# A change to a kernel

A Trainium2 kernel in Tile. Each change is traced through the code before it is run; then its result is given, and at the end why.

## The inputs

From the reference program:

~~~python
D_MODEL = 1024
BATCH = 1
SEQ = 512
DEPTH = 2
N_CONV_LAYERS = DEPTH // 2
N_ATTN_LAYERS = DEPTH - N_CONV_LAYERS
N_HEADS = 8
HEAD_DIM = D_MODEL // (2 * N_HEADS)
V_HEAD_DIM = 2 * HEAD_DIM
CONV_WIDTH = 31
FFN_CONV_WIDTH = 3
D_FF = ((8 * D_MODEL // 3 + 255) // 256) * 256
N_BUCKETS = 32
MAX_DISTANCE = 128
MAX_EXACT = N_BUCKETS // 2
Q_BLOCK = 128
EPS = 1e-6
DEPTH_2 = 1
A_HEADS = 8
A_HEAD_DIM = 64
A_WIDTH = A_HEADS * A_HEAD_DIM
IDX_HEADS = 4
IDX_DIM = 64
TOPK_MAX = 256
B_HEADS = 8
B_NOPE_DIM = 64
B_ROPE_DIM = 32
B_QK_DIM = B_NOPE_DIM + B_ROPE_DIM
B_V_DIM = 64
B_WIDTH = B_HEADS * B_V_DIM
Q_LORA = 256
KV_LORA = 128
ROPE_THETA = 10000.0
REL_BUCKETS = 32
REL_MAX_DIST = 128
N_BRANCHES = 2
D_FF_2 = 4 * D_MODEL
NEG_INF = -1e30
IN_SIZES = (A_WIDTH, A_HEAD_DIM, A_HEAD_DIM, IDX_HEADS * IDX_DIM, IDX_DIM, IDX_HEADS,
            Q_LORA, KV_LORA, B_ROPE_DIM, N_BRANCHES * D_MODEL)
D_IN = sum(IN_SIZES)
_drawn_inputs = setup_inputs
def setup_inputs(seed=0):
    out = dict(first_inputs(seed))
    for name, value in second_inputs(seed + 1).items():
        if name != "x":
            out[name + "_2"] = value
    return out
def setup_inputs(seed=0):
    import zlib
    import numpy as np
    out = dict(_drawn_inputs(seed))
    spreads = {}
    factors = {'cm_b1': 4.041,
     'cm_ln_b': 3.046,
     'lam': 3.021,
     'ffn_dwb': 3.052,
     'attn_norm_g_2': 7.311,
     'b_gate_2': 8.0,
     'q_latent_norm_g_2': 8.0,
     'kv_latent_norm_g_2': 8.0,
     'mlp_norm_g_2': 4.028,
     'final_norm_g_2': 2.769}
    for name, (base, spread) in spreads.items():
        noise = np.random.default_rng([zlib.crc32(name.encode()), seed]).standard_normal(out[name].shape)
        drawn = base * np.exp(spread * noise) if base else spread * noise
        out[name] = __import__('jax').numpy.asarray(drawn.astype(out[name].dtype))
    for name, factor in factors.items():
        out[name] = (out[name] * factor).astype(out[name].dtype)
    return out
~~~

## The kernel

This version passes the check below. Parts that the changes do not touch are left out, as marked.

~~~python
from contextlib import ExitStack
import itertools
import math
import concourse.bass as bass
import concourse.tile as tile
from concourse import mybir
from concourse._compat import with_exitstack
F32 = mybir.dt.float32
F32R = mybir.dt.float32r
BF16 = mybir.dt.bfloat16
I32 = mybir.dt.int32
AF = mybir.ActivationFunctionType
# ... lines 13 to 16 left out
S = 512
D = 1024
NT = 4
DFF = 2816
NF = DFF // 128
CW = 31
EPS = 1e-6
NEG = -1e30
SENT = -3.0e38
THR = [0, 1, 2, 3, 4, 5, 6, 7, 8, 9, 10, 11, 12, 13, 14, 15,
       16, 19, 21, 24, 27, 31, 35, 40, 46, 52, 59, 67, 77, 87, 99, 113]
LINIT = 0.8 - 0.6 * math.exp(-0.3 * 1)
PE_TAPS = [7, 9, 3, 6, 21, 14, 18, 22]
POOL_TAPS = [1, 3, 6, 4, 4, 2, 3, 0]
ACT_TAPS = [0, 1, 5, 4, 4, 0, 3, 0]
LO_POOL = (2, 0, 2, 1, 1)
PLAN = (3.55, 3.55, 4.55, 3.05, 1.4, 0.9, 0.25, 1.4, 1.15)
LAG = (2, 3)
LALD = (2, 4)
# ... lines 36 to 41 stand in the diff
DELAY = 12
CONV_MOD = (2, 3)
FFN_MOD = ()
FFN_RATE = 2
TICKS = [2, 3, 2, 2, 1, 1, 1, 1]
INS = ['x', 'mod_w', 'mod_b', 'norm_g', 'cm_b2', 'lam', 'rel_bias', 'positions_2', 'rel_bias_2', 'final_norm_g_2']
class Pair:
    def __init__(self, his, los):
        self.his, self.los = his, los
    def hi(self, k, a=0, b=S):
        return self.his[k // 2][:, k % 2, a:b]
    def lo(self, k, a=0, b=S):
        return self.los[k // 2][:, k % 2, a:b]
class Builder:
    def __init__(self, ctx, tc, t):
        self.tc, self.nc, self.t = tc, tc.nc, t
        E = ctx.enter_context
        self.gp = E(tc.tile_pool(name="g", bufs=48))
        self.cp = E(tc.tile_pool(name="c", bufs=1))
        self.smp = E(tc.tile_pool(name="sm", bufs=24))
        self.pp = E(tc.tile_pool(name="ps", bufs=8, space=PSUM))
        self.dp = E(tc.tile_pool(name="dr", bufs=1, space=DRAM))
        self.uid = 0
        self.pieces = {}
        self.specs, self.aux, _ = piece_list()
        self.n_dma = self.n_split = self.n_got = 0
        self.la, self.ld = 3, 5
# ... lines 69 to 79 left out
    def G(self, shape, dt=F32, n="g"):
        return self.gp.tile(shape, dt, tag="g", name=self.nm(n))
# ... lines 82 to 90 left out
    def _dma(self):
        i = self.n_dma
        key, shape, off = self.specs[i]
# ... lines 94 to 97 left out
    def _split(self):
        i = self.n_split
        while self.n_dma <= i:
# ... lines 101 to 103 left out
        hi, lo = self.G(shape, F32R, n="wh"), self.G(shape, F32R, n="wl")
        if self.hi_dve and i % self.hi_dve == 0:
            self.nc.vector.tensor_copy(hi, raw)
        else:
            self.nc.scalar.copy(hi, raw)
        pool = i % 2 if self.lo_pool == 2 else self.lo_pool
        (self.nc.gpsimd if pool else self.nc.vector).tensor_tensor(out=lo, in0=raw, in1=hi, op=ALU.subtract)
        self.pieces[i] = (hi, lo)
        self.n_split += 1
    def ahead(self, n=None):
        while self.n_split < min(self.n_got + (self.la if n is None else n), len(self.specs)):
            self._split()
        while self.n_dma < min(self.n_got + self.ld, len(self.specs)):
            self._dma()
    def get(self, key):
        i = self.n_got
        assert self.specs[i][0] == key, (self.specs[i][0], key)
        self.n_got += 1
        self.ahead()
        self.tick()
        return self.pieces.pop(i)
    def tick(self, n=None):
        for _ in range(self.bgrate if n is None else n):
            if self.late and self.late[0][1] <= 0:
                try:
                    next(self.late[0][2])
                except StopIteration:
                    self.late.pop(0)
            for e in self.late:
                e[1] -= 1
            while self.bg:
                try:
                    next(self.bg[0][1])
                    break
                except StopIteration:
                    self.bg.pop(0)
    def finish(self, tag):
        while any(b[0] == tag for b in self.bg):
            t, g = self.bg.pop(0)
            for _ in g:
                pass
        while any(e[0] == tag for e in self.late):
            for _ in self.late.pop(0)[2]:
# ... lines 147 to 150 left out
    def rstd(self, ss, n, w=1):
        sd = self.SM(w)
        self.nc.scalar.activation(out=sd, in_=ss, func=AF.Sqrt, scale=1.0 / n, bias=self.eps)
# ... lines 154 to 156 left out
    def mm3(self, ps, lh, ll, rh, rl, start, stop):
        mm = self.nc.tensor.matmul
        mm(ps, lh, rh, start=start, stop=False)
        mm(ps, lh, rl, start=False, stop=False)
        mm(ps, ll, rh, start=False, stop=stop)
    def up_mm(self, ps, w, h, a=0, b=S, nk=8, m=128):
        wh, wl = w
        for k in range(nk):
            self.mm3(ps[:m, a:b], wh[:, k, :m], wl[:, k, :m], h.hi(k, a, b), h.lo(k, a, b), k == 0, k == nk - 1)
    def newpair(self, nk, n="h"):
        return Pair([self.G([128, 2, S], F32R, n=n + "h") for _ in range((nk + 1) // 2)],
                    [self.G([128, 2, S], F32R, n=n + "l") for _ in range((nk + 1) // 2)])
    def mac_pool(self, acc, src, s, first=False, act=False):
        nc, n = self.nc, src.shape[-1]
        p = acc if first else self.G([128, n], n="mp")
        if act:
            nc.scalar.activation(out=p, in_=src, func=AF.Copy, scale=s)
        else:
            nc.gpsimd.tensor_tensor(out=p, in0=src, in1=s.to_broadcast([128, n]), op=ALU.mult)
        if not first:
            nc.gpsimd.tensor_tensor(out=acc, in0=acc, in1=p, op=ALU.add)
    def mod_chunk(self, l, j, kind, g=None, act=None):
# ... lines 179 to 181 left out
        def load(k):
            r = self.G([128, 1024], n="mraw")
            nc.sync.dma_start(out=r, in_=t['mod_w'][l, k * 128:(k + 1) * 128, j * 1024:(j + 1) * 1024])
            raws.append(r)
# ... lines 186 to 200 left out
        self.late.append([f'm{l}{j}', self.delay, self.mod_end(l, j, kind, g, acc, gb if kind == 'bc' else None)])
    def mod_end(self, l, j, kind, g, acc, gb):
        nc = self.nc
        if kind == 'col':
# ... lines 205 to 208 left out
            self.mod[l, j] = self.mod_fin(ps, l, j, g, 0, 8)
        else:
# ... lines 211 to 215 left out
            self.mod[l, j] = gb
        yield
    def mod_fin(self, ps, l, j, g, k0, n, o=None):
# ... lines 219 to 223 left out
        if g is not None:
            nc.vector.scalar_tensor_tensor(out=oo, in0=oo, scalar=1.0, in1=g[:, k0:k0 + n], op0=ALU.add, op1=ALU.mult)
# ... lines 226 to 228 left out
    def rstd2(self, ss):
        nc = self.nc
        nb, sd, r = self.SM(1), self.SM(1), self.SM(1)
        nc.vector.tensor_scalar(out=nb, in0=ss[:, 0:1], scalar1=1.0 / D, scalar2=EPS, op0=ALU.mult, op1=ALU.add)
        nc.scalar.activation(out=sd, in_=ss[:, 1:2], func=AF.Sqrt, scale=1.0 / D, bias=nb)
        nc.vector.reciprocal(out=r, in_=sd)
        return r
    def xr_of(self, tok, spill=True, ss=None):
# ... lines 237 to 251 left out
        for tok in range(NT):
# ... lines 253 to 255 left out
    def transp(self, src, nb=8):
        out = []
        for q in range((nb + 3) // 4):
# ... lines 259 to 262 left out
            out.append(ps)
        return out
    def evac_mod(self, ps, tok, h, A, sh):
        nc = self.nc
        hf = self.G([128, 8, 128], n="hf")
        for k in range(8):
            nc.scalar.activation(out=hf[:, k, :], in_=ps[k // 4][:, k % 4, :], func=AF.Identity,
                                 scale=A[:, k:k + 1], bias=sh[:, k:k + 1])
# ... lines 271 to 277 left out
    def evac_gain(self, ps, tok, h, g):
        hf = self.G([128, 8, 128], n="hf")
        for k in range(8):
            gk = g[:, k:k + 1] if g.shape[1] > 1 else g[:, 0:1]
            self.nc.scalar.activation(out=hf[:, k, :], in_=ps[k // 4][:, k % 4, :], func=AF.Copy, scale=gk)
# ... lines 283 to 290 left out
    def norm_end(self, tok, ps, gb):
        nc = self.nc
        x, y, ss, sx, junk = self.x[tok], self.y0.pop(tok), self.ssn[:, tok, :], self.ssx[:, tok, :], self.junk[:, 0:512]
# ... lines 294 to 297 left out
        for i, yy in enumerate((y, y1)):
            xx = x[:, i * 512:i * 512 + 512]
            nc.vector.scalar_tensor_tensor(out=xx, in0=yy, scalar=r, in1=xx, op0=ALU.mult, op1=ALU.add)
            nc.scalar.activation(out=junk, in_=xx, func=AF.Square, accum_out=sx[:, i:i + 1])
    def down(self, act, nk, key, chain, T, E, tail=4, bias=None, early=False, tokens=None):
        nc = self.nc
        pk = list(range(0, nk, 2))
        def mm(ps, tok, w, k0, n):
            a, b = tok * 128, tok * 128 + 128
            for i in range(n):
                k = k0 + i
                self.mm3(ps, act.hi(k, a, b), act.lo(k, a, b), w[0][:, i, :], w[1][:, i, :],
# ... lines 310 to 316 left out
        ps = [self.PS(n="acc") for _ in range(NT)]
        if tokens:
            la, self.la = self.la, 0
            rate, self.bgrate = self.bgrate, 0
            ws = [self.get((key, 0, k0)) for k0 in pk]
            self.bgrate = rate
            for tok in range(NT):
                tokens(tok)
                self.la = min(la, tok)
# ... lines 326 to 332 left out
        else:
            for k0 in pk:
                w = self.get((key, 0, k0))
# ... lines 336 to 342 left out
        ps = [self.PS(n="acc") for _ in range(NT)]
        head, tl = pk[:-tail], pk[-tail:]
        if head:
            for k0 in head:
                w = self.get((key, 1, k0))
# ... lines 348 to 351 left out
        ws = [(self.get((key, 1, k0)), k0, min(2, nk - k0)) for k0 in tl]
        def part(tok, a, b):
# ... lines 354 to 358 left out
        part(0, 0, n)
        chain[1](0, ps[0])
        part(1, 0, n)
        chain[1](1, ps[1])
        T(0)
        E(0)
        part(2, 0, n)
        chain[1](2, ps[2])
        part(3, 0, n // 2)
        T(1)
        E(1)
        part(3, n // 2, n)
        self.ahead(4)
        chain[1](3, ps[3])
    def down8(self, act, key, chain, T, E, bias=None, pre=None):
        nc = self.nc
        la, self.la = self.la, 0
        rate, self.bgrate = self.bgrate, 0
        ws = [self.get((key, 0, k0)) for k0 in range(0, 8, 2)]
        self.bgrate = rate
        for tok in range(NT):
            if pre:
                while not pre(tok):
                    yield
            a, b = tok * 128, tok * 128 + 128
            ps = []
            for half in range(2):
                p = self.PS(n="acc")
                ps.append(p)
                if bias is not None:
                    for i, bt in enumerate(bias):
                        nc.tensor.matmul(p, self.ones1r, bt[:, half * 512:half * 512 + 512], start=i == 0, stop=False)
                for k in range(8):
                    w = ws[half * 4 + k // 2]
                    self.mm3(p, act.hi(k, a, b), act.lo(k, a, b), w[0][:, k % 2, :], w[1][:, k % 2, :],
                             k == 0 and bias is None, k == 7)
                    if k % 2 and not half and not tok:
                        ws.append(self.get((key, 1, k - 1)))
                    if k == 1 and half == 1 and tok >= 2:
                        self.ahead(min(la, tok - 1))
                    if k == 3 and half == 1:
                        chain[0](tok, ps[0])
                    if k == 5 and half == 1 and tok:
                        T(tok - 1)
                        E(tok - 1)
                    if k < 7:
                        yield
                self.tick(rate)
            chain[1](tok, ps[1])
            if tok == NT - 1:
                self.la = la
                self.ahead()
            yield
    def start_units(self, units, h, T, E, nA=4, first=2):
        ps = []
        for i in range(nA):
            key, m, post = units[i]
            w = self.get(key)
            p = self.PS(n="up")
            ps.append((w, p, m, post))
            self.up_mm(p, w, h, 0, 256, m=m)
            if i == 0 and first == 2:
                T(2)
                E(2)
            if i == (2 if first == 2 else 1):
                T(3)
                E(3)
# ... lines 426 to 429 left out
    def units(self, units, h):
        for key, m, post in units:
            w = self.get(key)
# ... lines 433 to 435 left out
GATE_ORDER = [8, 9, 10, 11, 12, 13, 14, 15, 0, 1, 2, 3, 4, 5, 6, 7]
def piece_list():
    P, lay, aux = [], [], {}
    off = [0]
    def add(key, shape, fn):
        P.append((key, shape, off[0]))
        lay.append(fn)
        off[0] += shape[0] * shape[1] * shape[2]
    def up(key, w, cols, nk=8):
# ... lines 445 to 447 left out
        add(key, [128, nk, sum(n for _, n in cols)], fn)
    def down(key, w, nk):
        for half in range(2):
            for k0 in range(0, nk, 2):
                n = min(2, nk - k0)
                add((key, half, k0), [128, n, 512], lambda i, k0=k0, n=n, half=half: [
                    w(i)[k0 * 128:(k0 + n) * 128, half * 512:half * 512 + 512].reshape(n, 128, 512).transpose(1, 0, 2)])
    W = START_PAIRS * 128
    for k in range(8):
        add(('w1k', k), [128, 1, 2 * W], lambda i, k=k: [
# ... lines 458 to 472 left out
    down('wo', lambda i: i['w_o'][0], 8)
# ... lines 474 to 486 left out
    add('uqr', [128, 2, 256], lambda i: uq(i, 64, 96))
    up(('in', 'aq', 1), wi, [(128, 128)])
    add('ukv', [128, 1, 1024], lambda i: [
        i['w_ukv_2'][0].reshape(128, 8, 128)[:, :, 64 * q:64 * q + 64].reshape(128, 1, 512) for q in range(2)])
    up(('in', 'aq', 2), wi, [(256, 128)])
    add('uqn', [128, 2, 512], lambda i: uq(i, 0, 64))
# ... lines 493 to 510 left out
    for key, shape, o in P[n:]:
        aux[key] = (o, shape)
# ... lines 513 to 533 left out
def layout(inputs):
# ... lines 535 to 537 left out
    for fn in lay:
        v = fn(inputs)
        parts.append(np.ascontiguousarray(v[0] if len(v) == 1 else np.concatenate(v, axis=-1)).reshape(-1))
    d = {n: np.ascontiguousarray(inputs[n]) for n in INS}
    d['w_all'] = np.concatenate(parts)
    d['cols'] = np.ascontiguousarray(np.concatenate([f(inputs).reshape(n, 128).T for _, n, f in COL_VECS], axis=1))
# ... lines 544 to 555 left out
def program(b, t, out, stop):
# ... lines 557 to 560 left out
        for tok in range(NT):
# ... lines 562 to 575 left out
    b.mod = {}
# ... lines 577 to 579 left out
    h = b.newpair(8)
# ... lines 581 to 591 left out
    def m_acc(k0, nk):
        ac = accs[k0] = b.G([128, 2, nk * 128], n="macc")
        for k in range(8):
            for c in (1, 0):
# ... lines 596 to 600 left out
                else:
                    nc.vector.scalar_tensor_tensor(out=ac[:, c, :], in0=w, scalar=b.cact[:, k:k + 1], in1=ac[:, c, :],
                                                   op0=ALU.mult, op1=ALU.add)
# ... lines 604 to 614 left out
        for tok in range(NT):
            nc.tensor.transpose(ps[:, tok, :], xrs[tok][:, k * 128:k * 128 + 128], b.ident)
        return ps
    def h_evac(k, ps):
        p = ps.rearrange("p a c -> p (a c)")
        hf = b.G([128, 512], n="hf")
        nc.scalar.activation(out=h.hi(k), in_=p, func=AF.Identity, scale=A0[:, k:k + 1], bias=sh0[:, k:k + 1])
        nc.scalar.activation(out=hf, in_=p, func=AF.Identity, scale=A0[:, k:k + 1], bias=sh0[:, k:k + 1])
        nc.vector.tensor_sub(h.lo(k), hf, h.hi(k))
# ... lines 624 to 627 left out
    def diags(js):
        for j in js:
            dg[j] = []
            for k in range(PE_TAPS[j]):
                if k % 8 == 0:
                    dg[j].append((b.G([128, 8, 128], F32R, n="dh"), b.G([128, 8, 128], F32R, n="dl")))
                for tt, d in zip((taph, tapl), dg[j][k // 8]):
                    nc.scalar.activation(out=d[:, k % 8, :], in_=b.ident, func=AF.Copy,
                                         scale=tt[:, k * 8 + j:k * 8 + j + 1].bitcast(F32))
# ... lines 637 to 639 left out
    b.la, b.ld, b.lo_pool = 0, 0, True
# ... lines 641 to 643 left out
    for tok in range(NT):
        nc.sync.dma_start(out=b.x[tok], in_=t['x'][0, tok * 128:tok * 128 + 128, :])
    for _ in m_acc(*START_GROUPS[0]):
# ... lines 647 to 659 left out
    def steps(n):
        for _ in range(n):
            next(gemv, None)
    steps(8)
    b.ahead(2)
    acc = [b.PS(n="up") for _ in range(2 * START_PAIRS)]
    b.bg = [(k, b.mod_chunk(*a, act=CONV_MOD)) for k, a in [
        ('m02', (0, 2, 'bc', ng[0, 1])), ('m04', (0, 4, 'col', b.col('n02'))), ('m03', (0, 3, 'col'))]]
    for k in range(8):
        if k < 5:
            b._dma()
        else:
            b.ld = 5
# ... lines 673 to 675 left out
        wh, wl = b.get(('w1k', k))
        n = len(acc)
        def mms(i0, i1):
            for i in range(i0, i1):
                b.mm3(acc[i], wh[:, 0, i * 128:i * 128 + 128], wl[:, 0, i * 128:i * 128 + 128], h.hi(k), h.lo(k),
# ... lines 681 to 692 left out
        else:
            next(ex, None)
            next(ex, None)
# ... lines 696 to 698 left out
    b.la, b.ld, b.lo_pool = 3, 5, False
# ... lines 700 to 702 left out
    for i in range(2):
        b2.append(b.G([1, 1024], F32R, n="b2s"))
    nc.vector.tensor_copy(b2[0], brow)
    nc.vector.tensor_sub(b2[1], brow, b2[0])
    z = [b.G([128, 2, S], n="z") for _ in range(4)]
    u, zp, pz = {}, {}, {}
    def glu(j, pa, pg):
# ... lines 710 to 713 left out
        nc.vector.scalar_tensor_tensor(out=uf[:, CW - 1:], in0=pa, scalar=cb1[:, j:j + 1], in1=sg,
                                       op0=ALU.add, op1=ALU.mult)
# ... lines 716 to 718 left out
    def conv_pe(j):
# ... lines 720 to 722 left out
        for k in range(n):
            dh, dl = dg[j][k // 8]
            b.mm3(zp[j], dh[:, k % 8, :], dl[:, k % 8, :], uh[:, k:k + S], ul[:, k:k + S], k == 0, k == n - 1)
        dg.pop(j)
        k = CW - 1
        pz[j] = b.G([128, 512], n="pz")
        nc.scalar.activation(out=pz[j], in_=uf[:, k:k + S], func=AF.Identity, scale=taps[:, k * 8 + j:k * 8 + j + 1],
                             bias=cdwb[:, j:j + 1])
        k = CW - 2 - POOL_TAPS[j]
        nc.scalar.activation(out=z[j // 2][:, j % 2, :], in_=uf[:, k:k + S], func=AF.Copy, scale=taps[:, k * 8 + j:k * 8 + j + 1])
        for k in range(CW - 1 - POOL_TAPS[j], CW - 1):
            b.mac_pool(pz[j], uf[:, k:k + S], taps[:, k * 8 + j:k * 8 + j + 1], act=k >= CW - 1 - ACT_TAPS[j])
    def conv_dve(j):
# ... lines 736 to 739 left out
        for i, k in enumerate(ks):
            a = pend[i % 2]
            nc.vector.scalar_tensor_tensor(out=a, in0=uf[:, k:k + S], scalar=taps[:, k * 8 + j:k * 8 + j + 1], in1=a,
                                           op0=ALU.mult, op1=ALU.add)
        nc.vector.tensor_add(zz, zz, zp.pop(j))
        nc.vector.tensor_add(zz, zz, pz.pop(j))
        u.pop(j)
# ... lines 747 to 749 left out
    for j in range(8):
        b.tick(TICKS[0])
        next(rb, None)
        if START_PAIRS + j < 8:
            q = START_PAIRS + j
            pa, pg = b.PS(n="up"), b.PS(n="up")
            b.up_mm(pa, b.get(('w1', 'a', q)), h)
            if j == 0:
# ... lines 758 to 760 left out
                for _ in ex:
                    pass
                conv_pe(0)
            b.up_mm(pg, b.get(('w1', 'g', q)), h)
        next(rb, None)
        for _ in range(6):
            next(dgen, None)
# ... lines 768 to 778 left out
    for _ in rb:
        pass
    a_ = b.newpair(8)
# ... lines 782 to 784 left out
    def ln_stat(tok):
# ... lines 786 to 788 left out
        for q in range(2):
# ... lines 790 to 793 left out
            pst[tok].append(p)
# ... lines 795 to 798 left out
    def ln_norm(tok):
# ... lines 800 to 804 left out
        pst.pop(tok)
    def ln_put(tok):
        pb = b.transp(zn.pop(tok))
        hf = b.G([128, 8, 128], n="hf")
        for k in range(8):
            nc.scalar.activation(out=hf[:, k, :], in_=pb[k // 4][:, k % 4, :], func=AF.Silu,
                                 scale=lng[:, k:k + 1], bias=lnb[:, k:k + 1])
# ... lines 812 to 833 left out
    def mk_chain(gb):
        def end(tok, ps):
            b.norm_end(tok, ps, gb())
            xr[tok] = b.xr_of(tok, ss=b.ssx[:, tok, :])
        return (lambda tok, ps: b.norm_half(tok, ps, gb())), end
    def T(tok):
        tp[tok] = b.transp(xr.pop(tok))
    def T_keep(tok):
        tp[tok] = b.transp(xr[tok])
    def ffn(l, fin):
# ... lines 844 to 846 left out
        def conv3(ps, j):
# ... lines 848 to 850 left out
            nc.scalar.activation(out=o, in_=ps, func=AF.Identity, scale=dw[:, 88 + j:89 + j], bias=dwb[:, j:j + 1])
            nc.vector.scalar_tensor_tensor(out=o[:, 1:], in0=ps[:, :S - 1], scalar=dw[:, 44 + j:45 + j], in1=o[:, 1:],
                                           op0=ALU.mult, op1=ALU.add)
            nc.vector.scalar_tensor_tensor(out=o[:, 2:], in0=ps[:, :S - 2], scalar=dw[:, j:j + 1], in1=o[:, 2:],
                                           op0=ALU.mult, op1=ALU.add)
# ... lines 856 to 862 left out
        def post_v(j):
            def f(ps):
                o = conv3(ps, NF + j)
                g = pend.pop(j)
                nc.vector.tensor_mul(o, o, g)
                if j % 2 == 0:
                    inter.his.append(b.G([128, 2, S], F32R, n="ih"))
                    inter.los.append(b.G([128, 2, S], F32R, n="il"))
                nc.scalar.copy(inter.hi(j), o)
                nc.vector.tensor_sub(inter.lo(j), o, inter.hi(j))
            return f
        units = []
        for j in range(NF):
            units.append((('fi', l, 'g', j), 128, post_g(j)))
            units.append((('fi', l, 'v', j), 128, post_v(j)))
        return units, inter
    def run_ffn(l, E, h, bg, rate, chain, T2, E2):
        units, inter = ffn(l, None)
        b.bg += bg
        b.bgrate = rate
        b.start_units(units, h, T, E, first=3)
        b.down(inter, NF, ('fo', l), chain, T2, E2)
    b.bgrate = FFN_RATE
    h = b.newpair(8)
    def E_mod(h, l, ja, js):
        def E(tok):
            if tok == 0:
                b.finish(f'm{l}{ja}')
                b.finish(f'm{l}{js}')
            b.evac_mod(tp.pop(tok), tok, h, b.mod[l, ja], b.mod[l, js])
        return E
    E = E_mod(h, 0, 4, 3)
    b.reload()
    for i, _ in enumerate(b.down8(a_, 'w2', mk_chain(lambda: b.finish('m02') or b.mod[0, 2]), T, E, bias=b2, pre=ln_tok)):
# ... lines 897 to 900 left out
    def lam_gen():
# ... lines 902 to 913 left out
        nc.vector.scalar_tensor_tensor(out=nlam, in0=le[:, 0:1], scalar=-1.0, in1=le[:, 1:2], op0=ALU.mult, op1=ALU.add)
        nc.vector.tensor_scalar(out=nlam, in0=nlam, scalar1=-LINIT, scalar2=None, op0=ALU.add)
# ... lines 916 to 920 left out
    holder = {}
    def E_kv(tok):
        if tok == 0:
            holder['kv'] = b.newpair(8)
        b.evac_gain(tp.pop(tok), tok, holder['kv'], b.col('kvg'))
    run_ffn(0, E, h, mods, FFN_RATE, mk_chain(lambda: b.mod[0, 5]), T_keep, E_kv)
# ... lines 927 to 931 left out
    hkv, hq = holder['kv'], b.newpair(8)
    E_q = E_mod(hq, 1, 1, 0)
    v = [b.G([128, 1024], n="v") for _ in range(NT)]
    for half in range(2):
        la, b.la = b.la, 0
        ws = [b.get(('wv', half, k0)) for k0 in range(0, 8, 2)]
        b.la = la
        for tok in range(NT):
            p = b.PS(n="v")
            a, e = tok * 128, tok * 128 + 128
            for k in range(8):
                w = ws[k // 2]
                b.mm3(p, hkv.hi(k, a, e), hkv.lo(k, a, e), w[0][:, k % 2, :], w[1][:, k % 2, :], k == 0, k == 7)
            nc.vector.tensor_copy(v[tok][:, half * 512:half * 512 + 512], p)
            if half == 0:
                if tok < 2:
                    T_keep(2 + tok)
                    E_kv(2 + tok)
                b.ahead(tok + 1)
            else:
                T(tok)
                E_q(tok)
                b.ahead(tok)
    o = [b.G([128, 1024], n="o") for _ in range(NT)]
    oss = [b.C([128, 8], n="oss") for _ in range(NT)]
    kt, qt, bt = {}, {}, {}
    for q in range(2):
        bts = b.G([128, 4, 256], n="bt")
        a0 = sk1[4 * q:4 * q + 1, 0, 127:128]
# ... lines 961 to 980 stand in the diff
        nf = max(0, n - 256)
        sc = []
        for c in range(2):
            p = b.PS(n="sc")
            nc.tensor.matmul(p[:, :n], qt[hd][c * 64:c * 64 + 64, qb * 128:qb * 128 + 128],
                             kt[hd][c * 64:c * 64 + 64, :n], start=True, stop=True)
            sc.append(p)
        m = b.SM(4)
        nm = b.SM(2)
        rs = b.SM(4)
        pt = b.G([128, 2, 512], n="p")
        bts = bt[hd][:, 128:256] if qb == 0 else bt[hd]
        for c in range(2):
            if nf:
                nc.vector.reduce_max(m[:, c:c + 1], sc[c][:, :nf], axis=AX.X)
            nc.vector.tensor_tensor_reduce(out=pt[:, c, nf:n], in0=sc[c][:, nf:n], in1=bts, scale=1.0,
                                           scalar=m[:, c:c + 1] if nf else -3.0e38, op0=ALU.add, op1=ALU.max,
                                           accum_out=m[:, 2 + c:3 + c])
        nc.vector.tensor_scalar(out=nm, in0=m[:, 2:4], scalar1=-1.0, scalar2=None, op0=ALU.mult)
        for c in range(2):
            if nf:
                nc.scalar.activation(out=pt[:, c, :nf], in_=sc[c][:, :nf], func=AF.Exp, bias=nm[:, c:c + 1],
                                     accum_out=rs[:, c:c + 1])
            nc.scalar.activation(out=pt[:, c, nf:n], in_=pt[:, c, nf:n], func=AF.Exp, bias=nm[:, c:c + 1],
                                 accum_out=rs[:, 2 + c:3 + c])
        ri = b.SM(2)
        def comb():
            tot = rs[:, 2:4]
            if nf:
                nc.vector.tensor_add(tot, rs[:, 0:2], rs[:, 2:4])
            nc.vector.reciprocal(out=ri, in_=tot)
            cf = b.SM(1)
            nc.vector.scalar_tensor_tensor(out=cf, in0=tot[:, 0:1], scalar=ri[:, 1:2], in1=nlam, op0=ALU.mult, op1=ALU.mult)
            nc.vector.scalar_tensor_tensor(out=pt[:, 0, :n], in0=pt[:, 1, :n], scalar=cf, in1=pt[:, 0, :n],
                                           op0=ALU.mult, op1=ALU.add)
        return (pt, comb), ri
    def attn1_t(hd, qb, pc):
        pt = pc[0]
# ... lines 1019 to 1021 left out
        at = b.G([128, 4, 128], n="at")
        nc.scalar.copy(at[:, :qb + 1, :], p[:, :qb + 1, :])
        return at
    def attn1_v(hd, qb, at, ri):
# ... lines 1026 to 1029 left out
        nc.scalar.activation(out=oo, in_=p, func=AF.Copy, scale=ri[:, 0:1])
        nc.scalar.activation(out=b.junk[:, 0:128], in_=p, func=AF.Square, scale=ri[:, 0:1], accum_out=oss[qb][:, hd:hd + 1])
    def pipeline(todo, s, tr, pv, fill, done=None, lag=(2, 3), mid=None):
        st1, st2 = {}, {}
        n = len(todo)
        for i in range(n + lag[1]):
            if mid and MID < 2 and 0 <= i - 1 < n:
                mid(*st1[i - 1])
            if i < n:
                st1[i] = s(*todo[i])
            if mid and MID == 2 and 0 <= i - 1 < n:
                mid(*st1[i - 1])
            fill(i, 0)
            j = i - lag[0]
            if 0 <= j < n:
                st2[j] = tr(*todo[j], st1[j][0])
            fill(i, 1)
            j = i - lag[1]
            if 0 <= j < n:
                pv(*todo[j], st2.pop(j), st1.pop(j)[1])
                if done:
                    done(j)
# ... lines 1052 to 1058 stand in the diff
    h = b.newpair(8)
    E = E_mod(h, 1, 4, 3)
    def done(j):
        hd, tok = todo[j]
        if hd < 7:
            return
# ... lines 1065 to 1071 stand in the diff
                                in1=r.unsqueeze(2).to_broadcast([128, 8, 128]), op=ALU.mult)
        age[tok] = 0
# ... lines 1074 to 1093 stand in the diff
        dump()
    ang2, mlg, bgt, qlg, kvl = [b.col(n) for n in ('ang', 'mlg', 'bgt', 'qlg', 'kvl')]
    def E_b2(tok):
        if tok == 0:
            holder['h2'] = b.newpair(8)
        b.evac_gain(tp.pop(tok), tok, holder['h2'], ang2)
    b.lo_pool = LO_POOL[1]
    run_ffn(1, E, h, [('rope', rope_tables(b, t))], 1, mk_chain(lambda: b.mod[1, 5]), T, E_b2)
    if stop == 'ffn1':
        dump()
    second(b, t, out, stop, T, tp, xr, holder, E_b2, bias2, pipeline, bgt, qlg, kvl, mlg, dump)
def second(b, t, out, stop, T, tp, xr, holder, E_b2, bias2, pipeline, bgt, qlg, kvl, mlg, dump):
    nc = b.nc
    h2 = holder['h2']
    b.finish('rope')
    cm, (sin_t, cos_t) = b.cm, b.trig
    ident16 = b.C([128, 128], BF16, n="ident16")
    b.lo_pool = LO_POOL[2]
    nc.vector.tensor_copy(ident16, b.ident)
    SWAP = [(j + 16) % 32 for j in range(32)]
    def G2(n):
        g = b.G([128, 2, 512], n=n)
        return [g[:, 0, :], g[:, 1, :]]
    ikt, akt = G2("ikak")
    iqt = G2("iqt")
    aqt = G2("aqt") + G2("aqt")
    mix, krope = G2("mix")
    cq = G2("cq") + G2("cq")[:1]
    gates = {}
    def p_ikak(ps):
# ... lines 1124 to 1134 left out
    def cp(dst, scale=1.0):
        def f(ps):
            nc.scalar.activation(out=dst, in_=ps, func=AF.Copy, scale=scale)
# ... lines 1138 to 1140 left out
    b.start_units(units, h2, T, E_b2)
    cn = b.newpair(2, n="cqn")
    ckn = b.newpair(1, n="ckn")
    def latent(src, g, n, dst):
        pb = b.PS(n="lat")
        sq = [b.G([128, 512], n="sq") for _ in src]
# ... lines 1147 to 1152 left out
        nc.scalar.activation(out=R, in_=pb, func=AF.Sqrt, scale=1.0 / n, bias=b.eps)
        nc.vector.reciprocal(out=R, in_=R)
        for i, s in enumerate(src):
            nc.vector.scalar_tensor_tensor(out=s, in0=s, scalar=g[:, i:i + 1], in1=R, op0=ALU.mult, op1=ALU.mult)
            nc.scalar.copy(dst.hi(i), s)
            nc.vector.tensor_sub(dst.lo(i), s, dst.hi(i))
        yield
    l1, l2 = latent([cq[2]], kvl, 128, ckn), latent(cq[:2], qlg, 256, cn)
    next(l1)
    next(l2)
    b.units([(('in', 'iq', 0), 128, cp(iqt[0]))], h2)
    next(l1)
    b.units([(('in', 'iq', 1), 128, cp(iqt[1]))], h2)
    next(l2)
    b.units([(('in', 'av_kr_iw'), 100, p_mix)], h2)
    qh = [b.G([128, 2, 512], n="qh") for _ in range(4)]
    kh = [b.G([128, 2, 512], n="kh") for _ in range(4)]
# ... lines 1170 to 1174 left out
    for tok in range(NT):
# ... lines 1176 to 1178 left out
    def kv_up():
        wh, wl = b.get('ukv')
        for j in range(4):
            p = b.PS(n="uk")
            b.mm3(p, wh[:, 0, j * 128:j * 128 + 128], wl[:, 0, j * 128:j * 128 + 128], ckn.hi(0), ckn.lo(0), True, True)
# ... lines 1184 to 1188 left out
        for tok in range(NT):
            a, e = tok * 128, tok * 128 + 128
            p = b.PS(n="vb")
            b.mm3(p, ckn.hi(0, a, e), ckn.lo(0, a, e), wh[:, 0, 512:], wl[:, 0, 512:], True, True)
# ... lines 1193 to 1195 left out
    def qn_up():
        wh, wl = b.get('uqn')
        for j in range(4):
            p = b.PS(n="uq")
            for k in range(2):
                b.mm3(p, wh[:, k, j * 128:j * 128 + 128], wl[:, k, j * 128:j * 128 + 128], cn.hi(k), cn.lo(k), k == 0, k == 1)
# ... lines 1202 to 1204 left out
    def qr_up():
        wh, wl = b.get('uqr')
        for j in range(2):
            p = b.PS(n="uq")
            for k in range(2):
                b.mm3(p, wh[:, k, j * 128:j * 128 + 128], wl[:, k, j * 128:j * 128 + 128], cn.hi(k), cn.lo(k), k == 0, k == 1)
# ... lines 1211 to 1220 left out
    def unit_gen(key, act, post, nk=8):
        w = b.get(key)
        p = b.PS(n="unit")
        for k in range(nk):
            b.mm3(p, w[0][:, k, :], w[1][:, k, :], act.hi(k), act.lo(k), k == 0, k == nk - 1)
# ... lines 1226 to 1229 left out
    def alternate(x, y, n):
        for _ in x:
            for _ in range(n):
                next(y, None)
        for _ in y:
# ... lines 1235 to 1237 left out
    def select():
        for qb in range(1, NT):
# ... lines 1240 to 1242 left out
            for hd in range(4):
# ... lines 1244 to 1248 left out
                nc.scalar.activation(out=rl[:, :n], in_=p[:, :n], func=AF.Relu, scale=0.125)
                if hd == 0:
                    nc.vector.tensor_scalar(out=wk[:, :n], in0=rl[:, :n], scalar1=iw[:, qb, 0:1], scalar2=None, op0=ALU.mult)
                else:
                    nc.vector.scalar_tensor_tensor(out=wk[:, :n], in0=rl[:, :n], scalar=iw[:, qb, hd:hd + 1],
                                                   in1=wk[:, :n], op0=ALU.mult, op1=ALU.add)
                yield
            nc.gpsimd.affine_select(out=wk[:, n - 128:n], in_=wk[:, n - 128:n], pattern=[[-1, 128]],
                                    compare_op=ALU.is_ge, fill=SENT, base=0, channel_multiplier=1)
# ... lines 1258 to 1266 left out
    b.bg.append(('sel', select()))
    b.la, b.ld = LALD
# ... lines 1269 to 1278 left out
    def mla_s(hd, qb):
# ... lines 1280 to 1288 left out
        nc.vector.tensor_tensor_reduce(out=pt[:, n - 128:n], in0=sc[:, n - 128:n], in1=cm, scale=1.0,
                                       scalar=mf if qb else -3.0e38, op0=ALU.add, op1=ALU.max, accum_out=m)
# ... lines 1291 to 1293 left out
        if qb:
            nc.scalar.activation(out=pt[:, :n - 128], in_=sc[:, :n - 128], func=AF.Exp, bias=nm, scale=SCB,
                                 accum_out=rs[:, 0:1])
        nc.scalar.activation(out=pt[:, n - 128:n], in_=pt[:, n - 128:n], func=AF.Exp, bias=nm, scale=SCB,
                             accum_out=rs[:, 1:2])
        ri = b.SM(1)
        def fin():
            if qb:
                nc.vector.tensor_add(ri, rs[:, 0:1], rs[:, 1:2])
                nc.vector.reciprocal(out=ri, in_=ri)
            else:
                nc.vector.reciprocal(out=ri, in_=rs[:, 1:2])
        return (pt2, fin), ri
    def dsa_s(hd, qb):
# ... lines 1308 to 1317 left out
        m, nm, rs, ri = b.SM(1), b.SM(1), b.SM(1), b.SM(1)
        nc.vector.tensor_tensor_reduce(out=pt[:, :n], in0=sc[:, :n], in1=bt[:, :n], scale=1.0, scalar=-3.0e38,
                                       op0=ALU.add, op1=ALU.max, accum_out=m)
        nc.vector.tensor_scalar(out=nm, in0=m, scalar1=-1.0, scalar2=None, op0=ALU.mult)
        nc.scalar.activation(out=pt[:, :n], in_=pt[:, :n], func=AF.Exp, bias=nm, accum_out=rs)
        return (pt2, lambda: nc.vector.reciprocal(out=ri, in_=rs)), ri
# ... lines 1324 to 1328 left out
        at = pt2[:, 1, :].rearrange("p (a c) -> p a c", c=128)
        nc.vector.tensor_copy(at[:, :qb + 1, :], p[:, :qb + 1, :])
        return at
    def mk_v(val, od):
        def f(hd, qb, at, ri):
# ... lines 1334 to 1336 left out
            nc.scalar.activation(out=od[qb][:, hd * 64:hd * 64 + 64], in_=p, func=AF.Copy, scale=ri)
# ... lines 1338 to 1340 left out
    def gate(j):
        def f(ps):
            if j % 2 == 0:
                gates[j // 2] = b.G([128, 2, 512], n="gate")
            nc.scalar.activation(out=gates[j // 2][:, j % 2, :], in_=ps, func=AF.Tanh, scale=0.5, bias=hb[:, j:j + 1])
        return f
    def branch_b(j):
        def f(ps):
            g = gates[4 + j // 2][:, j % 2, :]
            nc.vector.scalar_tensor_tensor(out=g, in0=g, scalar=1.0, in1=ps, op0=ALU.add, op1=ALU.mult)
        return f
    yb, oa, ya = b.newpair(4, n="yb"), [], []
    vals = {'m': mk_v(lambda kb, hd: vb[kb][:, hd * 64:hd * 64 + 64], ob), 'd': mk_v(lambda kb, hd: av[:, kb, :], oa)}
    fillers = [unit_gen(('gate', j), h2, gate(j)) for j in GATE_ORDER]
    fillers += [unit_gen(('br', 'b', j), yb, branch_b(j), nk=4) for j in range(8)]
    todo = [('m', hd, qb) for qb in range(4) for hd in range(8)] + [('d', hd, qb) for qb in range(4) for hd in range(8)]
    age = {}
# ... lines 1358 to 1365 left out
    def advance():
        for kt in age:
            age[kt] += 1
            if age[kt] == 3:
                cmaj(kt[1], ob if kt[0] == 'm' else oa, yb if kt[0] == 'm' else ya[0])
        while fillers:
            try:
                next(fillers[0])
                return
            except StopIteration:
                fillers.pop(0)
    def s_of(kind, hd, qb):
        if kind == 'd' and not oa:
            oa.extend(G2("oa") + G2("oa"))
        if kind == 'd' and qb and qb not in msk:
            while qb not in msk:
                b.tick(1)
        return (mla_s if kind == 'm' else dsa_s)(hd, qb)
    def v_of(kind, hd, qb, at, ri):
        vals[kind](hd, qb, at, ri)
    def done(j):
        kind, hd, qb = todo[j]
        if hd == 7:
            if kind == 'd' and not ya:
                ya.append(b.newpair(4, n="ya"))
            age[kind, qb] = 0
    plan = [PLAN[i] for i in range(8) for _ in range(8)] + [PLAN[8]] * 8
    owed = [0.0]
    def fill(i, part):
        owed[0] += plan[i] / 2
        while owed[0] >= 1:
            owed[0] -= 1
            advance()
        b.tick(1)
    pipeline(todo, s_of, lambda kind, hd, qb, pt: att_t(hd, qb, *pt), v_of, fill, done, LAG)
    while fillers or any(age[kt] < 3 for kt in age):
        advance()
    b.la, b.ld = LALD2
    b.lo_pool = LO_POOL[4]
    b.lo_pool = LO_POOL[4]
    mg = b.newpair(8, n="mg")
    for j in range(8):
        pa = b.PS(n="bra")
        b.up_mm(pa, b.get(('br', 'a', j)), ya[0], nk=4)
        m0, m1 = gates[j // 2][:, j % 2, :], gates[4 + j // 2][:, j % 2, :]
        nc.vector.scalar_tensor_tensor(out=m0, in0=m0, scalar=1.0, in1=pa, op0=ALU.add, op1=ALU.mult)
        nc.vector.tensor_add(m0, m0, m1)
        nc.scalar.activation(out=mg.hi(j), in_=m0, func=AF.Copy, scale=0.5)
        nc.vector.scalar_tensor_tensor(out=mg.lo(j), in0=m0, scalar=0.5, in1=mg.hi(j), op0=ALU.mult, op1=ALU.subtract)
# ... lines 1415 to 1425 left out
    def E3(tok):
        if tok == 0:
            holder['h3'] = b.newpair(8)
        b.evac_gain(tp.pop(tok), tok, holder['h3'], mlg)
    b.reload()
    for _ in b.down8(mg, 'wout', (add0, chain3), T, E3):
# ... lines 1432 to 1434 left out
    h3 = holder['h3']
    fg = b.G([128, 1024], n="fg")
    nc.sync.dma_start(out=fg, in_=t['final_norm_g_2'].partition_broadcast(128))
    def relu2(q, inter):
        def mk(j):
            def f(ps):
# ... lines 1441 to 1443 left out
                if j % 2 == 0:
                    inter.his.append(b.G([128, 2, S], F32R, n="ih"))
                    inter.los.append(b.G([128, 2, S], F32R, n="il"))
                nc.scalar.copy(inter.hi(j), r)
                nc.vector.tensor_sub(inter.lo(j), r, inter.hi(j))
# ... lines 1449 to 1461 left out
    b.start_units(relu2(0, inter), h3, T, E3, first=3)
# ... lines 1463 to 1466 left out
def rope_tables(b, t):
    nc = b.nc
    posi = b.G([128, 512], I32, n="posi")
    nc.sync.dma_start(out=posi, in_=t['positions_2'][0].partition_broadcast(128))
    posf = b.G([128, 512], n="posf")
    nc.vector.tensor_copy(posf, posi)
    rc = b.C([128, 2], n="rc")
    nc.sync.dma_start(out=rc, in_=t['k_rope'])
    yield
    ak_ = b.G([128, 2, 512], n="ang")
    ang, kk = ak_[:, 0, :], ak_[:, 1, :]
    nc.vector.tensor_scalar(out=ang, in0=posf, scalar1=rc[:, 0:1], scalar2=None, op0=ALU.mult)
    yield
    MAGIC = 12582912.0
    nc.vector.tensor_scalar(out=kk, in0=ang, scalar1=1.0 / (2 * math.pi), scalar2=MAGIC, op0=ALU.mult, op1=ALU.add)
    yield
    nc.vector.tensor_scalar(out=kk, in0=kk, scalar1=-MAGIC, scalar2=None, op0=ALU.add)
    yield
    c1, c2 = 6.28125, 0.0019340515136718750
    c3 = 2 * math.pi - c1 - c2
    for cc in (c1, c2, c3):
        nc.vector.scalar_tensor_tensor(out=ang, in0=kk, scalar=-cc, in1=ang, op0=ALU.mult, op1=ALU.add)
    nc.vector.tensor_scalar(out=ang, in0=ang, scalar1=math.pi, scalar2=-math.pi, op0=ALU.min, op1=ALU.max)
    yield
    trig = b.G([128, 2, 512], n="trig")
    sin_t, cos_t = trig[:, 0, :], trig[:, 1, :]
    nc.scalar.activation(out=sin_t, in_=ang, func=AF.Sin)
    yield
    nc.vector.tensor_scalar(out=sin_t, in0=sin_t, scalar1=rc[:, 1:2], scalar2=None, op0=ALU.mult)
    yield
    nc.vector.scalar_tensor_tensor(out=kk, in0=ang, scalar=-1.0, in1=ang, op0=ALU.mult, op1=ALU.max)
    nc.vector.tensor_scalar(out=kk, in0=kk, scalar1=-1.0, scalar2=math.pi / 2, op0=ALU.mult, op1=ALU.add)
    yield
    nc.scalar.activation(out=cos_t, in_=kk, func=AF.Sin)
    yield
    b.trig = sin_t, cos_t
    yield
def rel_biases(b, t):
# ... lines 1505 to 1519 left out
    nc.gpsimd.affine_select(out=cm, in_=cm, pattern=[[-1, 128]], compare_op=ALU.is_ge, fill=NEG, base=0,
# ... lines 1521 to 1560 left out
    while not b.branch:
# ... lines 1562 to 1565 left out
def general_bias(b, t, posf, bias2, cm):
# ... lines 1567 to 1571 left out
    acc = [b.G([128, 2, 512], n="acc") for _ in range(4)]
    for qb in range(NT):
# ... lines 1574 to 1578 left out
        nc.vector.tensor_scalar(out=dd[:, :n], in0=posf[:, :n], scalar1=-1.0, scalar2=pq, op0=ALU.mult, op1=ALU.add)
        for k in range(32):
# ... lines 1581 to 1585 left out
            for hd in range(8):
# ... lines 1587 to 1590 left out
                else:
                    nc.vector.scalar_tensor_tensor(out=a, in0=oh[:, :n], scalar=s, in1=a, op0=ALU.mult, op1=ALU.add)
        for hd in range(8):
# ... lines 1594 to 1596 left out
def _consts():
# ... lines 1598 to 1605 left out
    rope = np.stack([invf[p % 16], np.where(p % 32 < 16, -1.0, 1.0)], 1).astype(np.float32)
    return {'k_ident': np.eye(128, dtype=np.float32), 'k_onehot': np.concatenate([oh1, oh2], 1),
            'k_rope': np.ascontiguousarray(rope)}
# ... lines 1609 to 1624 left out
~~~

## The check

Each version is built for the chip and then run in the instruction-level simulator with its race detector on. The run must end, and the outputs must be finite and agree with the reference within bounds. A version can fail by a data race, a semaphore race, a deadlock, NaN or inf, wrong values, a read of memory that it has not written, or a refusal by the build. The simulator fills memory that was never written with NaN and refuses most reads of bytes that still belong to an earlier tile. Tile gives a tile its slot at its first write; tiles of one tag take their slots in the order in which the code first writes them, while other ready work may be reordered; a deadlock over slots is found when the kernel is built.

## Change 1, to the kernel above

~~~diff
--- before.py
+++ after.py
@@ -36,6 +36,8 @@
 LALD2 = (5, 6)
 LAG1 = (2, 4)
 MID = 2
+FILL1 = (3.84, 3)
+AGE = (6, 12)
 START_PAIRS = 3
 START_POOL = False
 START_GROUPS = [(0, 1), (1, 1), (2, 2), (4, 2), (6, 2)]
@@ -961,20 +963,26 @@
         nc.sync.dma_start(out=bts, in_=bass.AP(a0.tensor, a0.offset, [[383, 128], [128 * 384, 4], [1, 256]]))
         for i in range(4):
             bt[4 * q + i] = bts[:, i, :]
-    def proj(hd):
-        kq = b.G([128, 2, 512], n="kq")
-        kt[hd], qt[hd] = kq[:, 0, :], kq[:, 1, :]
+    wkq, ready = {}, set()
+    def proj(hd, part=None):
+        if part != 1:
+            kq = b.G([128, 2, 512], n="kq")
+            kt[hd], qt[hd] = kq[:, 0, :], kq[:, 1, :]
+        a, e = {None: (0, 512), 0: (0, 256), 1: (256, 512)}[part]
         for key, hh in (('wk', hkv), ('wq', hq)):
-            w = b.get((key, hd))
+            w = wkq.pop((key, hd)) if part == 1 else b.get((key, hd))
+            if part == 0:
+                wkq[key, hd] = w
             p = b.PS(n="kp")
             for k in range(8):
-                b.mm3(p, w[0][:, k, :], w[1][:, k, :], hh.hi(k), hh.lo(k), k == 0, k == 7)
+                b.mm3(p[:, a:e], w[0][:, k, :], w[1][:, k, :], hh.hi(k, a, e), hh.lo(k, a, e), k == 0, k == 7)
                 if k < 7:
                     yield
             if key == 'wk':
-                nc.vector.tensor_copy(kt[hd], p)
+                nc.vector.tensor_copy(kt[hd][:, a:e], p[:, a:e])
             else:
-                nc.scalar.activation(out=qt[hd], in_=p, func=AF.Copy, scale=0.125)
+                nc.scalar.activation(out=qt[hd][:, a:e], in_=p[:, a:e], func=AF.Copy, scale=0.125)
+                ready.add((hd, part))
             yield
     def attn1_s(hd, qb):
         n = (qb + 1) * 128
@@ -1052,7 +1060,7 @@
     for _ in proj(0):
         pass
     todo = [(hd, qb) for hd in range(6) for qb in range(4)]
-    todo += [(6, 0), (6, 1), (7, 0), (6, 2), (7, 1), (6, 3), (7, 2), (7, 3)]
+    todo += [(6, 0), (7, 0), (6, 1), (7, 1), (6, 2), (7, 2), (6, 3), (7, 3)]
     sg = b.C([128, 1], n="sg")
     nc.vector.tensor_scalar(out=sg, in0=b.col('subln'), scalar1=1.0 - LINIT, scalar2=None, op0=ALU.mult)
     age = {}
@@ -1065,7 +1073,7 @@
         if tok == 0:
             holder['oc'] = b.newpair(8)
             b.reload()
-            fillers.append(b.down8(holder['oc'], 'wo', mk_chain(lambda: b.mod[1, 2]), T, E, pre=lambda tok: age.get(tok, 0) >= 12))
+            fillers.append((b.down8(holder['oc'], 'wo', mk_chain(lambda: b.mod[1, 2]), T, E, pre=lambda tok: age.get(tok, 0) >= AGE[1]), 1))
         r = b.rstd(oss[tok], 128, w=8)
         nc.vector.tensor_tensor(out=o[tok].rearrange("p (h e) -> p h e", e=128),
                                 in0=o[tok].rearrange("p (h e) -> p h e", e=128),
@@ -1074,20 +1082,28 @@
     def advance():
         for tok in age:
             age[tok] += 1
-            if age[tok] == 6:
+            if age[tok] == AGE[0]:
                 b.evac_gain(b.transp(o[tok]), tok, holder['oc'], sg)
         while fillers:
             try:
-                next(fillers[0])
-                return
+                next(fillers[0][0])
+                return fillers[0][1]
             except StopIteration:
                 fillers.pop(0)
-    fillers = [proj(hd) for hd in range(1, 8)]
+        return 1
+    fillers = [(proj(hd), 1) for hd in range(1, 6)]
+    fillers += [(proj(hd, part), 0.5) for part in range(2) for hd in (6, 7)]
+    owed = [0.0]
     def fill(i, part):
-        n = (112 * (2 * i + part + 1)) // 52 - (112 * (2 * i + part)) // 52 if i < 26 else 4
-        for _ in range(n):
-            advance()
-    pipeline(todo, attn1_s, attn1_t, attn1_v, fill, done, LAG1, mid=lambda pc, ri: pc[1]())
+        owed[0] += (FILL1[0] if i < 25 else FILL1[1]) / 2
+        while owed[0] > 0:
+            owed[0] -= advance()
+    def scores(hd, qb):
+        need = (hd, None if hd < 6 else qb // 2)
+        while need not in ready:
+            owed[0] -= advance()
+        return attn1_s(hd, qb)
+    pipeline(todo, scores, attn1_t, attn1_v, fill, done, LAG1, mid=lambda pc, ri: pc[1]())
     while fillers:
         advance()
     if stop == 'attn':
~~~

### Trace

1. The diff, in order.
   - Constants `FILL1 = (3.84, 3)` and `AGE = (6, 12)` are added.
   - `proj(hd, part)` can compute columns 0:256 or 256:512 of `kt`/`qt`. It keeps the weight pieces in `wkq` between the parts and records readiness in `ready`. It touches pool tag "g" (48 slots) and the "kp" PSUM tiles.
   - `todo` alternates heads 6 and 7.
   - Fillers become (generator, cost) pairs, and `down8` is appended as one.
   - `fill` pays an `owed` balance, and `scores` advances until its projection is ready.

2. Column coverage. `attn1_s` reads `qt[hd][.., qb*128:qb*128+128]` and `kt[hd][.., :n]` with n = (qb+1)*128. For heads 6 and 7, qb 0 and 1 need columns up to 256, and `qb // 2` = 0 asks for part 0. For qb 2 and 3, n is 384 or 512, and part 1 is asked for. Are columns 0:256 certain when only part 1 is tested? The fillers run (6,0), (7,0), (6,1), (7,1), so part 0 always comes first. `ready.add` follows the copy of `qt`, and `wk` is evacuated before `wq`. Heads 0 to 5 use key `(hd, None)`, which part None adds, head 0 included. No unwritten read arises.

3. PSUM in the split. A new "kp" tile is taken per key and part. `mm3` with start=True at k == 0 clears the bits of its bank, per the Trainium skill's PSUM page. One group lives in that tile, and the evacuation reads only `p[:, a:e]`, which was written. N is 256 and fits one bank. The F32R operands come from `hi(k, a, e)`, a two-dimensional slice. This closes on those lines.

4. Order of `get`. The assertion needs wk6, wq6, wk7, wq7, then 'wo'. Part 0 of head 6 gets the first two, part 0 of head 7 the next two, and part 1 only pops from `wkq`. `down8` is appended at `done` of (7,0), item 25, in iteration 29. In that same iteration `scores(7, 2)` ran earlier and waited for `(7, 1)`, so no projection get remains. The order holds.

5. Can the Python loops fail to end? `advance` returns 1 with no fillers and 0.5 or 1 otherwise, so `while owed[0] > 0` ends. Every `need` is added by a queued generator or, for head 0, by `proj(0)`, which has already run. `down8` yields while `age < 12`, each `advance` raises `age`, and `while fillers` continues that. `done` for hd 7 now comes after (6, tok), because (6, q) precedes (7, q), so `o[tok]` is complete when scaled.

6. Timing of the split. A projection has 16 yields. Heads 1 to 5 cost 80. Part 0 of head 6 costs 8 (to 88), and part 0 of head 7 costs 8 (to 96 = 25 * 3.84). The get of wq7 falls near 92, and 24 * 3.84 = 92.16, so it falls at the end of iteration 23. `scores(6, 0)` is iteration 24 and `scores(7, 0)` is 25. Part 1 of head 6 starts at about iteration 25 and pops its pieces then. Through iteration 24, all four keys are held by later part 1 reads.

7. Slots of tag "g" at that place. Each slot is sized to the largest tile, such as `[128, 1024]` F32 at 4 KiB, so 48 slots take 192 KiB. A tile's slot is freed only after its last reader. Question: how many tiles first written before `pt` of item 24 have a reader after it?
   - `hkv` 4+4 and `hq` 4+4: 16, read by part 1.
   - `v` 4, `o` 4: 8, total 24.
   - `bts` for heads 4 to 7: 1, total 25.
   - Held weights wk6, wq6, wk7, wq7, hi and lo: 8, total 33.
   - `kq` of heads 6 and 7: 2, total 35. Head 5's last scores were item 23.
   - Pieces ahead: the last printed setting is `b.la, b.ld, b.lo_pool = 3, 5, False`. Three split pieces take 6 and two raws 2: total 43.
   - `pt` with `LAG1 = (2, 4)`: items 22, 23 and 24, total 46.
   - `at`: items 20 and 21, read by `attn1_v` at lag 4, total 48.

8. Is anything else alive? `mod[1, 2]` and `mod[1, 5]` are of kind 'bc', broadcast rows 1024 wide, read later by `mk_chain`. Their allocation is in the left-out part of `mod_chunk`. At 4 KiB each, two in pool "c" would need 8 KiB. The Trainium skill's SBUF page gives about 208 KiB usable, so 16 KiB is left outside "g" for `junk`, identity, taps, columns and small tiles. Tag "g" is therefore likelier, which gives a total of 50. The x tiles appear to be spilled, since `b.reload()` comes later, and are not counted.

9. Same count on the passing code. At most one key was held (2 slots instead of 8), giving 50 - 6 = 44, or 45 early when both `bts` are alive. That fits 48, so the counting agrees with a version that builds. The change adds 6 to a place with about 3 or 4 free.

10. Could reordering close it? The first writes of one tag keep code order. The `pt` of item 24 needs a slot freed by something ahead of it. The held weights are freed by part 1 matmuls, which come later in the code and follow further first writes. If the total exceeds 48, the build finds the cycle. Lines 927 to 931 are left out and could set smaller `la` and `ld`. With (2, 4) the total would be 48 and would just fit. The printed lines show 3 and 5.

11. Later phase. `down8` takes 8 slots for four pieces plus up to five raws, then 16. By then `hkv` and `hq` are free (16), and `oc` takes 8. Added together that is about 17 + 13 + 5 + 8 = 43. This place is not worse than before.

12. Weighing. Values, gets, readiness and PSUM close on printed lines. The one place that does not close is the slot count in iterations 24 and 25. It stands at 48 without the two broadcast rows and 50 with them, against 48 slots. A slot deadlock at the build is the expected first failure. The uncertainty rests on unseen look-ahead settings and on where the broadcast rows live.

Verdict before the run: it deadlocks (chance of passing: 42 in 100).

### Result

The version deadlocked.

~~~text
DeadlockException: Deadlock detected!
Tile at1415_8626 (needed by I-8627, InstTensorCopy from kernel.py::1031) is waiting for a slot of tag 'g' of pool 'g' (bufs=48); all of that tag's slots are held by at1400_8562, bt1068_7365, gbc642_4873, gbc932_6623, hh963_6775, hh964_6776, hh965_6777, hh966_6778, hh995_6929, hh996_6930, hh997_6931, hh998_6932, hl1000_6934, hl1001_6935, hl1002_6936, hl967_6779, hl968_6780, hl969_6781, hl970_6782, hl999_6933, kq1354_8382, kq1385_8507, o1055_7355, o1056_7356, o1057_7357, o1058_7358, p1396_8531, p1411_8598, v1003_6937, v1004_6938, v1005_6939, v1006_6940, wh1275_8093, wh1302_8192, wh1328_8284, wh1 [cut]
If the tiles on a line above must be live at the same time, raise bufs= for their tag or give some of them another tag.
  line 1638, in kernel: build(nc, arrays)
  line 1630, in build: with tile.TileContext(nc) as tc:
~~~

## Trying a fix

Step 8, resting on step 7, found it: 48 holders of tag 'g', including gbc642 and gbc932, block at1415_8626. Thirty-two names precede the weights; the partly cut remainder matches eight held halves plus look-ahead's six and two raws. Shrinking look-ahead keeps the split.

~~~diff
--- before.py
+++ after.py
@@ -966,4 +966,6 @@
     wkq, ready = {}, set()
     def proj(hd, part=None):
+        if part == 0:
+            b.la, b.ld = 1, 2
         if part != 1:
             kq = b.G([128, 2, 512], n="kq")
@@ -1073,4 +1075,5 @@
         if tok == 0:
             holder['oc'] = b.newpair(8)
+            b.la, b.ld = look
             b.reload()
             fillers.append((b.down8(holder['oc'], 'wo', mk_chain(lambda: b.mod[1, 2]), T, E, pre=lambda tok: age.get(tok, 0) >= AGE[1]), 1))
@@ -1092,4 +1095,5 @@
                 fillers.pop(0)
         return 1
+    look = b.la, b.ld
     fillers = [(proj(hd), 1) for hd in range(1, 6)]
     fillers += [(proj(hd, part), 0.5) for part in range(2) for hd in (6, 7)]
~~~

After wq7 the look-ahead is one split pair and one raw, 3 slots instead of 8, so step 8's 50 becomes 45, or 46 with three kq tiles. The old setting returns before down8, once part 1 has released the projection inputs. The remaining risk is a hidden deadlock in down8, with weights, oc and reloaded x live together, or in the 8 PSUM slots. Chance of passing: 79 in 100.

The patched version passed the check.

The run confirms that shrinking the look-ahead while part 0 holds its weights clears this slot deadlock, and down8's later phase also built and passed; the patched version was not run on a chip. The patch cures the fault. It keeps the split, the order of heads 6 and 7 and the cost accounting, and, from the start of part 0 until `done` restores `look`, cuts the look-ahead to one split piece and one raw. The run did not test the forecast's 45 or 46.

## Why change 1 failed

The rule, that a tile takes its slot at its first write and that first writes of one tag keep code order, is the check's. Tiles held for a reader that has to wait for further first writes therefore have to fit together with them in `bufs=48`. Before the change, each projection took one key at a time and released it before the next, so no key already taken waited behind another head.

On a chip. The build stops while the instructions are being ordered, so no program exists and nothing reaches a chip.

The trace in hindsight. The verdict before the run was right. Steps 7 and 8 decided it: the held weights and the look-ahead on top of the long-lived tiles, plus the two broadcast rows. Step 8's guess is settled by the two gbc tiles in tag "g", and step 10's doubt about left-out `la` and `ld` is largely closed, since (3, 5) accounts for the 16 remaining places.

False in step 10: "The `pt` of item 24 needs a slot". The waiting tile is an `at`; p1411, likely item 24, already holds a slot. Step 7 counts three `pt` and two `at`, but the message shows two and one among the holders: its count is taken at the first write of item 24's `pt`, before item 22's transposes, and ready work on another engine that needs no new slot of the tag, here `attn1_v` of item 20, can run first and free a tile. The full tag is thus 45 + 3 = 48 plus the waiter, where step 8 reached 50. Step 11's later phase passed in the patched version.

To carry over. When a change keeps tiles for a later reader, add their slots to those of the look-ahead pieces and of every other tile of that tag still waiting for a reader, at the moment most are held. Compare the sum, with the next first write, against `bufs`.
